# A change to a kernel

A Trainium2 kernel in Tile. Each change is traced through the code before it is run; then its result is given, and at the end why.

## The inputs

From the reference program:

~~~python
D_MODEL = 1024
BATCH = 1
SEQ = 256
DEPTH = 2
HEAD_DIM = 64
A_HEADS = 4
A_KEY_DIM = 64
A_VAL_DIM = 64
A_CHUNK = 16
B_CHANNELS = 256
B_KERNEL = 31
C_HEADS = 4
C_PATTERNS = ((128, 1), (512, 4), (2048, 16))
C_BLOCK = 64
D_HEADS = 4
D_KV_HEADS = 2
D_HALF_WINDOW = 128
ROPE_THETA = 500000.0
ROPE_DIM = HEAD_DIM // 4
FFN_DIM = 2816
N_EXPERTS = 8
TOP_K = 2
EXPERT_DIM = 3584
MOE_BLOCK = 128
A_WIDTH = A_HEADS * A_VAL_DIM
B_WIDTH = B_CHANNELS
C_WIDTH = C_HEADS * HEAD_DIM
D_WIDTH = D_HEADS * HEAD_DIM
MIX_WIDTH = A_WIDTH + B_WIDTH + C_WIDTH + D_WIDTH
IN_SIZES = (A_HEADS * A_KEY_DIM, A_HEADS * A_KEY_DIM, A_HEADS * A_KEY_DIM, A_WIDTH, A_WIDTH,
            B_CHANNELS, B_CHANNELS,
            C_WIDTH, C_WIDTH, C_WIDTH,
            D_WIDTH, D_KV_HEADS * HEAD_DIM, D_KV_HEADS * HEAD_DIM)
IN_WIDTH = sum(IN_SIZES)
DEEPNORM_ALPHA = (2 * DEPTH) ** 0.25
DEEPNORM_BETA = (8 * DEPTH) ** -0.25
LN_EPS = 1e-5
RMS_EPS = 1e-6
NEG_INF = -1e30
def setup_inputs(seed: int = 0) -> dict:
    key = jax.random.key(seed)
    ks = jax.random.split(key, 24)
    nrm = lambda k, shape, scale: jax.random.normal(k, shape, jnp.float32) * scale
    n_dense = (DEPTH + 1) // 2
    n_moe = DEPTH // 2
    return {
        "x": nrm(ks[0], (BATCH, SEQ, D_MODEL), 1.0),
        "c": nrm(ks[1], (BATCH, D_MODEL), 1.0),
        "positions": jnp.broadcast_to(jnp.arange(SEQ, dtype=jnp.int32), (BATCH, SEQ)),
        "w_ada": nrm(ks[2], (DEPTH, D_MODEL, 6 * D_MODEL), 0.1 * D_MODEL ** -0.5),
        "b_ada": nrm(ks[3], (DEPTH, 6 * D_MODEL), 0.01),
        "w_in": nrm(ks[4], (DEPTH, D_MODEL, IN_WIDTH), D_MODEL ** -0.5),
        "w_out": nrm(ks[5], (DEPTH, MIX_WIDTH, D_MODEL), DEEPNORM_BETA * MIX_WIDTH ** -0.5),
        "a_lower_bound": nrm(ks[6], (DEPTH, A_HEADS * A_KEY_DIM), 0.5),
        "a_norm_w": 1.0 + nrm(ks[7], (DEPTH, A_VAL_DIM), 0.02),
        "b_conv_w": nrm(ks[8], (DEPTH, B_KERNEL, B_CHANNELS), B_KERNEL ** -0.5),
        "b_conv_b": nrm(ks[9], (DEPTH, B_CHANNELS), 0.02),
        "b_norm_w": 1.0 + nrm(ks[10], (DEPTH, B_CHANNELS), 0.02),
        "b_norm_b": nrm(ks[11], (DEPTH, B_CHANNELS), 0.02),
        "d_sink": nrm(ks[12], (DEPTH, D_HEADS), 1.0),
        "ln_w": 1.0 + nrm(ks[13], (DEPTH, 2, D_MODEL), 0.02),
        "ln_b": nrm(ks[14], (DEPTH, 2, D_MODEL), 0.02),
        "ffn_w_up": nrm(ks[15], (n_dense, D_MODEL, 2 * FFN_DIM), D_MODEL ** -0.5),
        "ffn_w_down": nrm(ks[16], (n_dense, FFN_DIM, D_MODEL), DEEPNORM_BETA * FFN_DIM ** -0.5),
        "moe_router": nrm(ks[17], (n_moe, D_MODEL, N_EXPERTS), D_MODEL ** -0.5),
        "moe_w_up": nrm(ks[18], (n_moe, N_EXPERTS, D_MODEL, 2 * EXPERT_DIM), D_MODEL ** -0.5),
        "moe_w_down": nrm(ks[19], (n_moe, N_EXPERTS, EXPERT_DIM, D_MODEL), DEEPNORM_BETA * EXPERT_DIM ** -0.5),
    }
def setup_inputs(seed=0):
    import zlib
    import numpy as np
    out = dict(_drawn_inputs(seed))
    spreads = {}
    factors = {'b_ada': 3.317,
     'a_lower_bound': 4.691,
     'a_norm_w': 23.037,
     'b_conv_b': 4.759,
     'b_norm_w': 23.973,
     'b_norm_b': 8.0,
     'd_sink': 70.593}
    for name, (base, spread) in spreads.items():
        noise = np.random.default_rng([zlib.crc32(name.encode()), seed]).standard_normal(out[name].shape)
        drawn = base * np.exp(spread * noise) if base else spread * noise
        out[name] = __import__('jax').numpy.asarray(drawn.astype(out[name].dtype))
    for name, factor in factors.items():
        out[name] = (out[name] * factor).astype(out[name].dtype)
    return out
~~~

## The kernel

This version passes the check below. Parts that the changes do not touch are left out, as marked.

~~~python
import math
from contextlib import ExitStack
import numpy as np
import concourse.bass as bass
from concourse import mybir
F32 = mybir.dt.float32
F32R = mybir.dt.float32r
I32 = mybir.dt.int32
U32 = mybir.dt.uint32
U8 = mybir.dt.uint8
AF = mybir.ActivationFunctionType
ALU = mybir.AluOpType
AX = mybir.AxisListType
P = 128
S = 256
NB = S // P
D = 1024
KD = D // P
DEPTH = 2
NH = 4
HD = 64
# ... lines 22 to 27 left out
NE = 8
EDIM = 3584
FB = 256
NFB = FFN // FB
NEB = EDIM // FB
ALPHA = (2 * DEPTH) ** 0.25
LN_EPS = 1e-5
RMS_EPS = 1e-6
NEG = -1e30
RING = 8
RAW = 4
KS = ((4, 5, 0, 1, 6, 7, 2, 3), (4, 5, 2, 3, 0, 1, 6, 7))
TAIL = 4
AHEAD = 1
HOLD = 3
PAIRS = 6
ORDER = ("0513a24bcaacacacbbcabaabfcfbffff", "01a54a32cabcaabacbcacbabffcfa")
# ... lines 45 to 58 stand in the diff
    mult = (d <= 64).astype(np.int64) + (t[:, None] % 4 == t[None, :] % 4) + (t[:, None] % 16 == t[None, :] % 16)
    with np.errstate(divide="ignore"):
        bias_c = np.where(mult > 0, 8.0 * np.log(np.maximum(mult, 1)), 8.0 * NEG).astype(np.float32)
    bias_d = np.where(d <= 128, 0.0, 8.0 * NEG).astype(np.float32)
    bias = np.stack([bias_c, bias_d]).reshape(2, NB, P, S).transpose(2, 0, 1, 3)
    s, u = np.meshgrid(np.arange(P), np.arange(P), indexing="ij")
    masks = []
    for h in LEVELS:
        same = (s // (2 * h)) == (u // (2 * h))
        masks.append(same & (s // h % 2 != u // h % 2))
    masks.append(s == u)
    masks = np.stack(masks, axis=1).astype(np.float32)
    inv = (np.float64(THETA) ** (-np.arange(HR) * (2.0 / ROPE))).astype(np.float32)
    small = np.zeros((P, SMALL), np.float32)
    small[:, 0:P] = np.eye(P)
    small[:, P:2 * P] = s < u
    small[:, 2 * P:3 * P] = 1.0
    small[:, 3 * P:4 * P] = np.arange(P)
    small[:, 4 * P:4 * P + HR] = inv
# ... lines 78 to 83 stand in the diff
        "k_bias": np.ascontiguousarray(bias),
        "k_masks": np.ascontiguousarray(masks),
        "k_small": small,
    }
def lay_out(i):
    n = {k: np.asarray(v) for k, v in i.items()}
    o = {}
    o["x"] = n["x"].reshape(S, D)
    o["c"] = n["c"].reshape(1, D)
    o["pos"] = n["positions"].reshape(NB, P).T
# ... lines 94 to 100 left out
    order = np.concatenate([z, aq, ai, cq, ck, dq, dk, dv, cv, ag, bv, bg])
# ... lines 102 to 113 left out
    def up(w, nb):
        lead = w.shape[:-2]
        w = w.reshape(*lead, 2, 4, P, 2, nb, FB)
        k = len(lead)
        return w.transpose(*range(k), k + 4, k, k + 2, k + 1, k + 3, k + 5)
# ... lines 119 to 126 left out
def trunk(tc, a, dbg=None):
    nc = tc.nc
    ctx = ExitStack()
    V, A, T, G = nc.vector, nc.scalar, nc.tensor, nc.gpsimd
    const = ctx.enter_context(tc.tile_pool(name="const", bufs=1))
    base = ctx.enter_context(tc.tile_pool(name="base", bufs=1))
    sml = ctx.enter_context(tc.tile_pool(name="sml", bufs=2))
# ... lines 134 to 136 left out
        if dbg is not None and name in dbg:
            nc.gpsimd.dma_start(a[name], ap)
    def bank(tag):
        return psm.tile([P, 512], F32, name=tag, bufs=count[tag])
# ... lines 141 to 143 left out
    work = mix.enter_context(tc.tile_pool(name="mix", bufs=1))
    count = {"pa": 2, "pb": 1, "pc": 1, "wp": 4, "hT": 4, "qS": 2, "FL": 2, "qk": 2, "qT": 2, "att": 2, "attT": 2,
             "aff": 2}
    def s4(name, tag, dt=F32):
        return work.tile([P, 1024], dt, name=name, tag=tag, bufs=count.get(tag, 1))
    def s2(name, tag):
        return work.tile([P, 512], F32, name=name, tag=tag, bufs=count.get(tag, 1))
    def s1(name, dt=F32):
        return base.tile([P, 256], dt, name=name, tag="k1", bufs=8)
    lo_, hi_ = slice(0, HD), slice(HD, P)
    sc = work.tile([P, D], F32, name="sc")
    nc.scalar.dma_start(sc, a["c"].to_broadcast([P, D]))
    small = const.tile([P, SMALL], F32, name="small")
    nc.scalar.dma_start(small, a["k_small"])
# ... lines 158 to 163 stand in the diff
    x = const.tile([P, NB, D], F32, name="x")
    nc.scalar.dma_start(x, a["x"].rearrange("(b p) d -> p b d", p=P))
    lnc = const.tile([P, DEPTH, 2, 2, KD], F32, name="lnc")
    lbr = work.tile([P, DEPTH, NH], F32, name="lbr")
    mraw = s4("mraw", "FL")[:, 0:(len(LEVELS) + 1) * P].rearrange("p (m t) -> p m t", t=P)
    conv = work.tile([P, DEPTH, 2, CONV + 3], F32, name="conv")
    anw = work.tile([P, DEPTH, HD], F32, name="anw")
    pos = work.tile([P, NB], I32, name="pos")
    bias = work.tile([P, 2, NB, S], F32, name="bias")
# ... lines 173 to 183 left out
    def split_w(src, name):
        return halves(load_w(src, name), name)
    def load_w(src, name):
        w = raw(name)
        nc.sync.dma_start(w, src)
        return w
    held = []
    def halves(w, name, at=None):
        out = []
# ... lines 193 to 199 stand in the diff
                split(pair[:, 0], pair[:, 1], wj)
            out.append((pair[:, 0], pair[:, 1]))
        return out
    def mm3(ps, xh, xl, wh, wl, first, last):
        T.matmul(ps, xh, wh, start=first, stop=False)
        T.matmul(ps, xh, wl, start=False, stop=False)
        T.matmul(ps, xl, wh, start=False, stop=last)
    def split(h, lo, src):
        A.copy(h, src)
        return V.tensor_sub(lo, src, h.bitcast(F32))
# ... lines 210 to 212 left out
        V.tensor_scalar(ve, v, eps, None, op0=ALU.add)
        V.tensor_scalar(y.bitcast(U32), ve.bitcast(U32), 1, None, op0=ALU.logical_shift_right)
# ... lines 215 to 223 left out
        for _ in range(3):
# ... lines 225 to 231 left out
    def affine(name, ps, q, cw, cb, n=P, act=False, into=None):
# ... lines 233 to 242 left out
        ps = bank("pa")
# ... lines 244 to 269 left out
        for _ in range(n):
            next(ada, None)
    def gate_rows(l, piece, c):
        last = (l, piece) == (DEPTH - 1, 5)
# ... lines 274 to 317 left out
    def rotary_tables():
        pf = sml.tile([P, NB], F32, name="posf")
# ... lines 320 to 329 left out
        c2 = float((np.array([2 * math.pi - c1], np.float32).view(np.uint32) & np.uint32(0xFFFFF000)).view(np.float32)[0])
# ... lines 331 to 341 left out
    for j, rows in enumerate((lo_, hi_)):
# ... lines 343 to 366 left out
    def mixer(l, hT, meanwhile):
# ... lines 368 to 374 left out
        def tokens(chunk, out):
            ac = acc2()
# ... lines 377 to 383 left out
        def channels(chunk):
            ac = [acc2() for _ in range(2)]
            ps = [ac[c // 2][c % 2][:, 0:S] for c in range(4)]
            for k, (wh, wl) in weights(chunk):
                xh, xl = [t[:, k % 4] for t in hT[k // 4]]
# ... lines 389 to 437 left out
        for what in ORDER[l]:
# ... lines 439 to 448 left out
        for what in "abc":
# ... lines 450 to 452 left out
    def project_out(l, yT):
        accs = [acc2() for _ in range(NB)]
# ... lines 455 to 457 left out
        def step(k, b, w, hs=range(2)):
            wh, wl = w
# ... lines 460 to 463 left out
        ws = {}
# ... lines 465 to 514 left out
        ps = [products(b, U, W) for b in range(NB)]
# ... lines 516 to 539 left out
        for rows, sb, tb in ((lo_, 0, 1), (hi_, 1, 0)):
# ... lines 541 to 567 left out
        ps = bank("pc")[:, 0:S]
# ... lines 569 to 582 left out
        ps = bank("pa").rearrange("p (b n) -> p b n", b=NB)
# ... lines 584 to 594 left out
        ps = bank("pa").rearrange("p (j t) -> p j t", j=2)
# ... lines 596 to 601 left out
    def group_cd(l, qk, vc, put):
# ... lines 603 to 632 left out
        for g in range(2):
            y = s2("ycd", "ycd").rearrange("p (b n) -> p b n", b=NB)
            for b in range(NB):
                ls = sml.tile([P, NH], F32, name="ls")
                pairs = (((0, 2), (1, 3)), ((0, 1), (2, 3)))[g]
                ac = acc2()
                pT = []
                for i, pair in enumerate(pairs):
                    hs = slice(pair[0], pair[1] + 1, pair[1] - pair[0])
                    ps = ac[i].rearrange("p (h t) -> p h t", h=2)
                    for j, h in enumerate(pair):
                        ti, qc, kc, rows, _ = heads[4 * g + h]
# ... lines 645 to 666 left out
                    yield
                po = bank("pb")
                for i, pair in enumerate(pairs):
                    for j, h in enumerate(pair):
                        for sb in range(NB):
                            T.matmul(po[:, h * HD:(h + 1) * HD], pT[i][:, (2 * j + sb) * P:(2 * j + sb + 1) * P],
                                     heads[4 * g + h][4](sb), start=sb == 0, stop=sb == NB - 1)
                V.reciprocal(ls, ls)
                V.tensor_mul(y[:, b].rearrange("p (h d) -> p h d", h=NH), po[:, 0:256].rearrange("p (h d) -> p h d", h=NH),
# ... lines 676 to 700 stand in the diff
            n = slice(512 * h, 512 * h + 512)
            for j in range(2):
                wh, wl = wd[j]
                mm3(ac[h], gh[:, j], gl[:, j], wh[:, n], wl[:, n], first and j == 0, last and j == 1)
    def up_weights(src):
        for q in range(2):
            yield from split_w(src[q], "wup")
    def ffn(hT):
        accs = [acc2() for _ in range(NB)]
        rows = [lambda k, tb=slice(b * P, (b + 1) * P): [t[:, k % 4, tb] for t in hT[k // 4]] for b in range(NB)]
        def downs(f, gs):
            wd = split_w(a["f_dn"][f], "fdn")
            for b in range(NB):
                glu_down(accs[b], gs[b], wd, f == 0, f == NFB - 1)
        prev = None
        for f in range(NFB):
            gs = glu_up(up_weights(a["f_up"][f]), *rows)
            if prev is not None:
                downs(f - 1, prev)
            prev = gs
            feed(FEED[f])
            if f == 5:
# ... lines 723 to 758 stand in the diff
        nc.sync.dma_start(ring[n % RING], a["m_up"][e, f, i] if i < 2 else a["m_dn"][e, f])
    def start_fetching():
        for i in range(RING):
            ring.append(raw("ring") if i < RAW else work.tile([P, 2048], F32, name="rawb", bufs=RING - RAW))
            fetch(i)
    def moe(xn, cw, cb, g2):
        lg = sml.tile([P, NB, NE], F32, name="lg")
        of = const.tile([P, 4 * NB, NE], F32, name="of")
        ind, gate, rank = [of[:, NB * j:NB * j + NB] for j in range(3)]
        V.tensor_copy(of[:, 4 * NB - 1], slots[:, 0:NE])
        tops = []
        for b in range(NB):
# ... lines 771 to 785 left out
            tops.append((top, o2))
        show("d_lg", lg)
        ps = bank("pc")
        T.matmul(ps[:, 0:NE], tri, ind[:, 0], start=True, stop=True)
        T.matmul(ps[:, 8:16], ones, ind[:, 0], start=True, stop=False)
        T.matmul(ps[:, 8:16], tri, ind[:, 1], start=False, stop=True)
        T.matmul(ps[:, 16:24], ones, ind[:, 0], start=True, stop=False)
        T.matmul(ps[:, 16:24], ones, ind[:, 1], start=False, stop=True)
        V.tensor_copy(of[:, 2 * NB:3 * NB + 1], ps[:, 0:24].rearrange("p (b e) -> p b e", e=NE))
# ... lines 795 to 802 stand in the diff
                V.tensor_sub(d[:, 0:1], top[:, 0:1], top[:, 1:2])
                V.tensor_sub(d[:, 1:2], top[:, 1:2], top[:, 0:1])
                A.activation(d, d, AF.Sigmoid)
                for j in range(2):
                    V.tensor_scalar(o2[:, j], o2[:, j], d[:, j:j + 1], None, op0=ALU.mult)
                V.tensor_add(gate[:, b], o2[:, 0], o2[:, 1])
        pairs.extend(work.tile([P, 2, 1024], F32R, name=f"pair{i}") for i in range(PAIRS))
        accs = [acc2() for _ in range(2)]
# ... lines 811 to 822 stand in the diff
            V.scalar_tensor_tensor(key, of[:, 3 * NB], float(NE), prior, op0=ALU.mult, op1=ALU.add)
            big = s1("big").rearrange("p (m e) -> p m e", e=NE)
            V.tensor_tensor(big[:, 0:NE], key[:, None, :].to_broadcast([P, NE, NE]), key[:, :, None].to_broadcast([P, NE, NE]), op=ALU.is_gt)
            place_ = sml.tile([P, NE], F32, name="place")
            V.tensor_reduce(place_, big[:, 0:NE], axis=AX.X, op=ALU.add)
            one = s1("one")[:, 0:NE * NE].rearrange("p (m e) -> p m e", e=NE)
            V.tensor_tensor(one, turns[:, :, None].to_broadcast([P, NE, NE]), place_[:, None, :].to_broadcast([P, NE, NE]), op=ALU.is_equal)
            for h in range(2):
                o = of[:, 4 * h:4 * h + 4]
                big = s1("big").rearrange("p (j m e) -> p j m e", j=4, e=NE)
                V.tensor_mul(big, o[:, :, None, :].to_broadcast([P, 4, NE, NE]), one[:, None].to_broadcast([P, 4, NE, NE]))
                V.tensor_reduce(inT[:, 4 * h:4 * h + 4], big, axis=AX.X, op=ALU.add)
# ... lines 835 to 843 stand in the diff
            return [[t[:, j + b, q:q + 1] for b in range(NB)] for j in ((4 if r else 2) * NB, 0, NB)]
        def rows(q, r, n, xe, xr, tag="pc"):
            rank, ind, _ = of_turn(q, r)
            sel = work.tile([P, NB, P], F32, name="sel")
            for b in range(NB):
                V.tensor_scalar(sel[:, b, 0:n], slots[:, 0:n], rank[b], ind[b], op0=ALU.is_equal, op1=ALU.mult)
            yield
            for h in range(2):
                ps = bank(tag)
                for k in range(4):
                    kk = 4 * h + k
                    for b in range(NB):
                        T.matmul(ps[:, k * n:(k + 1) * n], xn[b][:, kk * P:(kk + 1) * P], sel[:, b, 0:n], start=b == 0, stop=b == NB - 1)
                yield from LAG
                t = affine("xef", ps, h, cw, cb, n, into=None if xr is None else xr[:, 4 * h:4 * h + 4].rearrange("p k t -> p (k t)"))
                if xe is not None:
                    split(*[xe[:, 4 * h:4 * h + 4, :, j] for j in range(2)], t[:, 0:4 * n].rearrange("p (k t) -> p k t", k=4))
# ... lines 861 to 872 stand in the diff
            yield
            ps = bank("pc").rearrange("p (k t) -> p k t", k=4)
            for b in range(NB):
# ... lines 876 to 936 stand in the diff
                while queue and next(queue[0], queue) is queue:
                    queue.pop(0)
# ... lines 939 to 1012 stand in the diff
            ys = [work.tile([P, 512], F32, name="y_e", bufs=2) for _ in range(2)]
            for q in range(2):
                V.tensor_mul(ys[q], ac[q], g2[:, 512 * q:512 * q + 512])
            mv = sml.tile([P, NB, 2], F32, name="bn_mv2")
            for b in range(NB):
                st = sml.tile([P, 2, 6], F32, name="bn_st")
                for q in range(2):
                    n = slice(512 * q, 512 * q + 512)
                    ps = bank("pa")
                    T.matmul(ps, pT[:, b], ys[q], start=True, stop=True)
                    V.tensor_add(x[:, b, n], x[:, b, n], ps)
                    V.bn_stats(st[:, q], x[:, b, n])
                V.bn_aggr(mv[:, b], st)
            r = rsqrt(mv[:, :, 1], LN_EPS, NB)
            for b in range(NB):
                for q in range(2):
                    n = slice(512 * q, 512 * q + 512)
# ... lines 1030 to 1095 stand in the diff
        for _ in back(0, 0, P, pTs[0]):
            pass
# ... lines 1098 to 1125 stand in the diff
        last = {}
        for q in range(2):
            if l == 0:
                feed(4)
                cw, cb = mods[0, 1], mods[0, 0]
            for b in range(NB):
                last[q, b] = to_T(src[b], b, q, hT, cw, cb, act=l > 0)
            if l == q == 0:
                early = load_w(a["w_in"][0, 0, 0], "win")
# ... lines 1135 to 1143 left out
        if l == 1:
            g2 = gate_rows(1, 5, mods[1, 5])
        accs = project_out(l, yT)
        cw, cb = ln_cols(l, 0, mods[l, 4], mods[l, 3])
        ys = accs
        xn = []
        if l == 0:
            hT = halves_T("hTf")
            for b in range(NB):
                t, done = normalise(b, *residual(b, ys[b], g1))
                xn.append(t)
                last = [to_T(t, b, q, hT, cw, cb) for q in range(2)]
            held.extend([done] + [last[0]] * HOLD)
        else:
            st = [residual(b, ys[b], g1) for b in range(NB)]
            mix.close()
            work = ctx.enter_context(tc.tile_pool(name="moe", bufs=1))
            count = {"pa": 2, "pb": 1, "pc": 1, "qk": 1, "qT": 2, "aff": 2}
# ... lines 1162 to 1166 left out
        if l == 0:
            accs = ffn(hT)
            g2 = mods["gate"]
# ... lines 1170 to 1190 left out
~~~

## The check

Each version is built for the chip and then run in the instruction-level simulator with its race detector on. The run must end, and the outputs must be finite and agree with the reference within bounds. A version can fail by a data race, a semaphore race, a deadlock, NaN or inf, wrong values, a read of memory that it has not written, or a refusal by the build. The simulator fills memory that was never written with NaN and refuses most reads of bytes that still belong to an earlier tile. Tile gives a tile its slot at its first write; tiles of one tag take their slots in the order in which the code first writes them, while other ready work may be reordered; a deadlock over slots is found when the kernel is built.

## Change 1, to the kernel above

~~~diff
--- before.py
+++ after.py
@@ -45,14 +45,15 @@
 LAG = (None,)
 PROJ = (1, 0)
 FEED = (2, 2, 2, 3, 3, 3, 3, 3, 3, 3, 0)
+QD = 32
 PACKED = 4 * P + HR
-PLACES = PACKED + HD + P
+FOLD4 = PACKED + HD + P
+PLACES = FOLD4 + QD + P
 SMALL = PLACES + 2 * NE
 LEVELS = (1, 2, 4, 8, 16, 32)
-TURNS = (0, 3, 4, 1, 7, 6, 5, 2)
-HEAVY = TURNS.index(1)
-LIGHT = 3
-SHARES = ((4, 3, 3, 2, 2), (3, 3, 3, 2, 1, 2), (3, 3, 3, 2, 1, 2))
+TURNS = (0, 7, 1, 6, 2, 5, 3, 4)
+SEGMENTS = ((0, 1), (2, 3), (4, 5), (6,), (7,))
+LEAD = (4, 0, 0)
 def shape_constants():
     t = np.arange(S)
     d = np.abs(t[:, None] - t[None, :])
@@ -78,6 +79,8 @@
     place = np.arange(P) % HD
     small[:, PACKED:PACKED + HD] = place[:, None] == np.arange(HD)
     small[:, PACKED + HD:PACKED + HD + P] = place - np.arange(P)
+    small[:, FOLD4:FOLD4 + QD] = (np.arange(P) % QD)[:, None] == np.arange(QD)
+    small[:, FOLD4 + QD:FOLD4 + QD + P] = np.arange(P) % QD
     small[:, PLACES:PLACES + NE] = TURNS
     small[:, PLACES + NE:] = [NE * S * 2] + [-e for e in range(1, NE)]
     return {
@@ -158,6 +161,7 @@
     ident, tri, ones = small[:, 0:P], small[:, P:2 * P], small[:, 2 * P:3 * P]
     slots, inv = small[:, 3 * P:4 * P], small[:, 4 * P:4 * P + HR]
     fold, place = small[:, PACKED:PACKED + HD], small[:, PACKED + HD:PACKED + HD + P]
+    fold4, slots4 = small[:, FOLD4:FOLD4 + QD], small[:, FOLD4 + QD:FOLD4 + QD + P]
     turns, prior = small[:, PLACES:PLACES + NE], small[:, PLACES + NE:PLACES + 2 * NE]
     bac = const.tile([P, DEPTH, 6, KD], F32, name="bac")
     nc.scalar.dma_start(bac, a["b_ada_c"])
@@ -193,7 +197,8 @@
         for j in range(2):
             wj = w[:, 1024 * j:1024 * j + 1024]
             if at is not None:
-                pair = pairs[(2 * at + j) % PAIRS]
+                pair = pairs[taken[0] % PAIRS]
+                taken[0] += 1
             else:
                 pair = work.tile([P, 2, 1024], F32R, name=f"{name}{j}", tag="wp", bufs=count["wp"])
             with tc.issue_after(held.pop(0).ins) if held else ExitStack():
@@ -676,25 +681,33 @@
                              ls[:, :, None].to_broadcast([P, NH, HD]))
             show(f"d_y{'cd'[g]}{l}", y)
             put(4 + 2 * g, y)
-    def glu_up(ws, *rows, into=None):
+    def glu_up(ws, *rows):
         ps = [bank("pa") for _ in rows]
         for i, w in enumerate(ws):
             for k in (2 * i, 2 * i + 1):
                 wh, wl = [t[:, 512 * (k % 2):512 * (k % 2) + 512] for t in w]
                 for p, x_ in zip(ps, rows):
                     mm3(p, *x_(k), wh, wl, k == 0, k == KD - 1)
-        out = []
-        for p in ps:
-            g = s1("g_act")
-            A.activation(g, p[:, 0:FB], AF.Silu)
-            V.tensor_mul(g, g, p[:, FB:2 * FB])
-            ps2 = bank("pb")
-            for j in range(2):
-                T.transpose(ps2[:, j * P:(j + 1) * P], g[:, j * P:(j + 1) * P], ident)
-            gh, gl = into or [s1(n, F32R).rearrange("p (j t) -> p j t", j=2) for n in ("g_h", "g_l")]
-            split(gh, gl, ps2[:, 0:FB].rearrange("p (j t) -> p j t", j=2))
-            out.append((gh, gl))
-        return out
+        return [glu_finish(glu_gate(p)) for p in ps]
+    def glu_gate(p):
+        g = s1("g_act")
+        A.activation(g, p[:, 0:FB], AF.Silu)
+        V.tensor_mul(g, g, p[:, FB:2 * FB])
+        return g
+    def glu_products(ws, x_):
+        p = bank("pa")
+        for i, w in enumerate(ws):
+            for k in (2 * i, 2 * i + 1):
+                wh, wl = [t[:, 512 * (k % 2):512 * (k % 2) + 512] for t in w]
+                mm3(p, *x_(k), wh, wl, k == 0, k == KD - 1)
+        return glu_gate(p)
+    def glu_finish(g):
+        ps2 = bank("pb")
+        for j in range(2):
+            T.transpose(ps2[:, j * P:(j + 1) * P], g[:, j * P:(j + 1) * P], ident)
+        gh, gl = [s1(n, F32R).rearrange("p (j t) -> p j t", j=2) for n in ("g_h", "g_l")]
+        split(gh, gl, ps2[:, 0:FB].rearrange("p (j t) -> p j t", j=2))
+        return gh, gl
     def glu_down(ac, g, wd, first, last):
         gh, gl = g
         for h in range(2):
@@ -723,36 +736,25 @@
                 mods["gate"] = gate_rows(0, 5, mods[0, 5])
         downs(NFB - 1, prev)
         return accs
-    def in_turn(q):
-        return [(q, g, i) for f in range(NEB + 1) for g, i in ((f, 0), (f, 1), (f - 1, 2)) if 0 <= g < NEB]
-    def together():
-        out, f = [], 0
-        for m, share in enumerate(SHARES):
-            g = 0
-            for j, n in enumerate(share):
-                out += [(m, "ups", f + j)] if j < len(share) - 1 else []
-                out += [(m, "first", 0)] if j == 0 else []
-                for _ in range(n):
-                    out.append((m, "light", g))
-                    g += 1
-                    if 0 < j < len(share) - 1 and _ == 0:
-                        out.append((m, "downs", f + j - 1))
-                    if j == len(share) - 2 and _ == n - 1:
-                        out.append((m, "downs", f + j))
-            f += len(share) - 1
-            out += [(m, "flush", 0)] + [(m, "end", g) for g in range(NEB)]
-        return out
-    def parts_together():
-        for m, what, f in together():
-            q = HEAVY if what in ("ups", "downs") else HEAVY + 1 + m
-            if what in ("ups", "light"):
-                yield from ((q, f, 0), (q, f, 1))
-            elif what in ("downs", "end"):
-                yield q, f, 2
-    GROUP = slice(3 * NEB * HEAVY, 3 * NEB * (HEAVY + LIGHT + 1))
-    plan = [p for q in range(NE) for p in in_turn(q)]
-    plan[GROUP] = parts_together()
-    ring, pairs, who = [], [], []
+    def parts_in(order):
+        for k in range(len(order) + 2):
+            if k < len(order):
+                yield from ((*order[k], i) for i in range(2))
+            if k >= 2:
+                yield (*order[k - 2], 2)
+    def blocks_of(q):
+        return [(q, f) for f in range(NEB)]
+    def merged(g):
+        h, lt = SEGMENTS[g]
+        n = NEB - LEAD[g]
+        at = [((f - LEAD[g] + 1) / n, 1, h, f) for f in range(LEAD[g], NEB)] + [((f + 0.9) / NEB, 0, lt, f) for f in range(NEB)]
+        return blocks_of(h)[:LEAD[g]] + [(q, f) for _, _, q, f in sorted(at)]
+    def in_pieces(g):
+        return [p for q in SEGMENTS[g] for p in parts_in(blocks_of(q))]
+    plan = []
+    for g, turns_ in enumerate(SEGMENTS):
+        plan += parts_in(merged(g)) if len(turns_) == 2 else in_pieces(g)
+    ring, pairs, who, taken = [], [], [], [0]
     def fetch(n):
         q, f, i = plan[n]
         e = who[q] if q else 0
@@ -795,8 +797,6 @@
         cnt = const.tile([P, 3, NE], I32, name="cnt")
         flag = const.tile([P, 2, NE], F32, name="flag")
         V.tensor_scalar(flag[:, 0], of[:, 3 * NB], HD + 0.5, None, op0=ALU.is_lt)
-        V.tensor_copy(cnt[:, 0], of[:, 3 * NB])
-        counts = [nc.values_load(cnt[0:1, 0, 0:1], min_val=0, max_val=S)]
         def gates():
             for b, (top, o2) in enumerate(tops):
                 d = sml.tile([P, 2], F32, name="topd")
@@ -811,12 +811,12 @@
         def columns(t, n, at=0):
             return t[:, at:at + KD * n * 2].rearrange("p (k t j) -> p k t j", k=KD, j=2)
         xes = [work.tile([P, KD * P * 2], F32R, name=f"xe{i}") for i in range(2)]
-        xo = []
+        xrs = [work.tile([P, KD, P], F32, name=f"xr{i}") for i in range(2)]
+        xls = [work.tile([P, KD, QD], F32, name=f"xl{i}") for i in range(2)]
+        xov = work.tile([P, KD, QD], F32, name="xov")
         pTs = [work.tile([P, NB, P], F32, name=f"pT{i}") for i in range(2)]
-        po = work.tile([P, NB, P], F32, name="pTo")
-        xrs = [work.tile([P, KD, P], F32, name=f"xr{i}") for i in range(2)]
-        xov = work.tile([P, KD, HD], F32, name="xov")
-        xl = [work.tile([P, KD, HD], F32, name=f"xl{i}") for i in range(2)]
+        pTl = [work.tile([P, NB, P], F32, name=f"pTl{i}") for i in range(2)]
+        pTo = work.tile([P, NB, P], F32, name="pTo")
         inT = const.tile([P, 5 * NB, NE], F32, name="inT")
         def take_turns():
             key = sml.tile([P, NE], F32, name="key")
@@ -835,9 +835,16 @@
             V.tensor_scalar(inT[:, 4 * NB:5 * NB], inT[:, 2 * NB:3 * NB], float(-P), None, op0=ALU.add)
             V.tensor_copy(cnt[:, 1:3], inT[:, 3 * NB:3 * NB + 2])
             V.tensor_scalar(flag[:, 1], inT[:, 3 * NB], HD + 0.5, None, op0=ALU.is_lt)
-            V.tensor_scalar(key[:, 0:1], inT[:, 3 * NB, HEAVY + LIGHT:HEAVY + LIGHT + 1], HD + 0.5, None, op0=ALU.is_gt)
-            V.tensor_scalar(key[:, 1:2], inT[:, 3 * NB, HEAVY:HEAVY + 1], P + HD + 0.5, None, op0=ALU.is_gt)
-            V.tensor_add(cnt[:, 0, 1:2], key[:, 0:1], key[:, 1:2])
+            n = len(LEAD)
+            ns = inT[:, 3 * NB, 0:2 * n].rearrange("p (s j) -> p s j", j=2)
+            kind = sml.tile([P, 4, n], F32, name="kind")
+            V.tensor_scalar(kind[:, 0], ns[:, :, 0], P + 0.5, 1.0, op0=ALU.is_gt, op1=ALU.add)
+            V.tensor_scalar(kind[:, 1], ns[:, :, 0], HD + 0.5, None, op0=ALU.is_gt)
+            V.tensor_scalar(kind[:, 2], ns[:, :, 0], P + QD + 0.5, None, op0=ALU.is_lt)
+            V.tensor_scalar(kind[:, 3], ns[:, :, 1], QD + 0.5, None, op0=ALU.is_lt)
+            V.tensor_mul(kind[:, 0:2], kind[:, 0:2], kind[:, 2:4])
+            V.tensor_mul(kind[:, 0], kind[:, 0], kind[:, 1])
+            V.tensor_copy(cnt[:, 0, 0:n], kind[:, 0])
             who.extend(nc.values_load(cnt[0:1, 2, q:q + 1], engines=[mybir.EngineType.SP], min_val=0, max_val=NE - 1) for q in range(NE))
         def of_turn(q, r):
             t = inT if q or r else of
@@ -861,12 +868,14 @@
         def back(q, r, n, pT):
             rank, _, gate = of_turn(q, r)
             ids = slots
-            if r == 0 or n < P:
+            if n == QD:
+                ids = slots4
+            elif r == 0 or n < P:
                 ids = s1("ids")[:, 0:P]
-            if r == 0:
-                V.scalar_tensor_tensor(ids, place, flag[:, min(q, 1), q:q + 1], slots, op0=ALU.mult, op1=ALU.add)
-            elif n < P:
-                V.tensor_add(ids, place, slots)
+                if r == 0:
+                    V.scalar_tensor_tensor(ids, place, flag[:, min(q, 1), q:q + 1], slots, op0=ALU.mult, op1=ALU.add)
+                else:
+                    V.tensor_add(ids, place, slots)
             wgt = work.tile([P, NB, P], F32, name="wgt")
             for b in range(NB):
                 V.tensor_scalar(wgt[:, b], ids, rank[b], gate[b], op0=ALU.is_equal, op1=ALU.mult)
@@ -876,61 +885,87 @@
                 T.transpose(ps[:, b], wgt[:, b], ident)
             yield from LAG
             V.tensor_copy(pT, ps[:, 0:NB])
-        def scatter(*sums):
+        def scatter(ac, pT, lies=lambda h: slice(0, P)):
             for h in range(2):
                 n = slice(512 * h, 512 * h + 512)
-                ys = []
-                for ac, _ in sums:
-                    y = work.tile([P, 512], F32, name="y_e", bufs=2)
-                    V.tensor_mul(y, ac[h], g2[:, n])
-                    ys.append(y)
+                p = lies(h)
+                y = work.tile([P, 512], F32, name="y_e", bufs=2)
+                V.tensor_mul(y[p], ac[h][p], g2[p, n])
                 yield
                 for b in range(NB):
                     ps = bank("pc")
-                    for i, (y, (_, pT)) in enumerate(zip(ys, sums)):
-                        T.matmul(ps, pT[:, b], y, start=i == 0, stop=i == len(sums) - 1)
+                    T.matmul(ps, pT[p, b], y[p], start=True, stop=True)
                     yield from LAG
                     V.tensor_add(x[:, b, n], x[:, b, n], ps)
-        def pair_sums(ws, xr):
+        def half_of(over):
+            return lambda h: slice(HD * (h ^ over), HD * (h ^ over) + HD)
+        def tiled_sums(n, ws, xr):
             ps = bank("pa")
+            m = P // n
             for k in range(KD):
-                i = k % 2
-                T.matmul(ps[HD * i:HD * i + HD], xr[:, k, 0:HD], ws[k // 4][:, 512 * (k % 4):512 * (k % 4) + 512],
-                         start=k < 2, stop=k >= KD - 2)
+                i = k % m
+                T.matmul(ps[n * i:n * i + n], xr[:, k, 0:n], ws[k // 4][:, 512 * (k % 4):512 * (k % 4) + 512],
+                         start=k < m, stop=k >= KD - m)
             s = s2("pk", "aff")
             A.copy(s, ps)
             return s
-        def pair_gate(s, g):
-            pf = bank("pb")[:, 0:4 * HD].rearrange("p (c t) -> p c t", c=4)
+        def tiled_gate(n, s):
+            pf = bank("pb")[:, 0:4 * n].rearrange("p (c t) -> p c t", c=4)
             for c in range(4):
-                T.matmul(pf[:, c], s[:, c * P:(c + 1) * P], fold, start=True, stop=True)
+                T.matmul(pf[:, c], s[:, c * P:(c + 1) * P], fold if n == HD else fold4, start=True, stop=True)
+            g = s1("pk_g")[:, 0:2 * n].rearrange("p (j t) -> p j t", j=2)
             A.activation(g, pf[:, 0:2], AF.Silu)
             V.tensor_mul(g, g, pf[:, 2:4])
-        def pair_g(s):
-            g = s1("pk_g")[:, 0:2 * HD].rearrange("p (j t) -> p j t", j=2)
-            pair_gate(s, g)
             return g
-        def pair_down(ac, g, wd, first, last):
+        def tiled_down(n, ac, over, g, wd, first, last):
             for h in range(2):
                 for j in range(2):
-                    T.matmul(ac[h][HD * j:HD * j + HD], g[:, j], wd[:, D * j + 512 * h:D * j + 512 * h + 512],
+                    i = j if n == HD else 2 * (h ^ over) + j
+                    T.matmul(ac[h][n * i:n * i + n], g[:, j], wd[:, D * j + 512 * h:D * j + 512 * h + 512],
                              start=first, stop=last)
-        def full_up(ws, xe):
-            return glu_up(ws, lambda k: (xe[:, k, :, 0], xe[:, k, :, 1]))[0]
         def split_part(q, f, i):
             n = plan.index((q, f, i))
-            return ahead[n] if n in ahead else halves(ring[n % RING], "wup" if i < 2 else "mdn", n)
-        def raw_part(q, f, i):
-            return ring[plan.index((q, f, i)) % RING]
+            return ahead[n] if n in ahead else halves(ring[n % RING], "wup" if i < 2 else "mdn", True)
         def over_with(q, f, i):
             n = plan.index((q, f, i))
             if n + RING < len(plan):
                 fetch(n + RING)
-        def parts_of(q, main, over):
-            out = [(main, columns(xes[q % 2], P) if main == P else xrs[q % 2], accs[q % 2])]
-            if over:
-                out.append((over, columns(xo[-1], P) if over == P else xov, accs[1 - q % 2]))
+        def used(q, f, which, parts, do):
+            pairs_ = [w for i in which for w in split_part(q, f, i)] if any(p[0] == P for p in parts) else None
+            tiled = any(p[0] < P for p in parts)
+            if not tiled:
+                for i in which:
+                    over_with(q, f, i)
+            tiles = [ring[plan.index((q, f, i)) % RING] for i in which]
+            out = [do(p, pairs_ if p[0] == P else tiles) for p in parts]
+            if tiled:
+                for i in which:
+                    over_with(q, f, i)
             return out
+        def segment(order, parts, early=lambda q, f: False):
+            taken[0] = 2 * AHEAD
+            ups, gs = {}, {}
+            def up(p, ws):
+                return glu_products(ws, lambda k: (p[1][:, k, :, 0], p[1][:, k, :, 1])) if p[0] == P else tiled_sums(p[0], ws, p[1])
+            for k in range(len(order) + 2):
+                if k < len(order):
+                    q, f = order[k]
+                    while early(q, f):
+                        tick()
+                    ups[k] = used(q, f, (0, 1), parts[q], up)
+                if 1 <= k <= len(order):
+                    q, f = order[k - 1]
+                    gs[k - 1] = [glu_finish(u) if p[0] == P else tiled_gate(p[0], u) for p, u in zip(parts[q], ups.pop(k - 1))]
+                if k >= 2:
+                    q, f = order[k - 2]
+                    of_part = {id(p): g for p, g in zip(parts[q], gs.pop(k - 2))}
+                    def down(p, ws):
+                        if p[0] == P:
+                            glu_down(p[2], of_part[id(p)], ws, f == 0, f == NEB - 1)
+                        else:
+                            tiled_down(p[0], p[2], p[3], of_part[id(p)], ws[0], f == 0, f == NEB - 1)
+                    used(q, f, (2,), parts[q], down)
+                tick(2)
         queue = []
         def tick(n=1):
             for _ in range(n):
@@ -939,74 +974,61 @@
         def drain():
             while queue:
                 tick()
-        def prepare(q, tag="pc"):
-            yield from rows(q, 0, P, columns(xes[q % 2], P), xrs[q % 2], tag)
-            yield from back(q, 0, P, pTs[q % 2])
-        def prepare_over(q, over):
-            yield from rows(q, 1, over, *((columns(xo[-1], P), None) if over == P else (None, xov)))
-            yield from back(q, 1, over, po)
-        def prepare_group():
-            yield from prepare_over(HEAVY, HD)
-            yield from rows(HEAVY + 1, 0, HD, None, xl[0])
-        def used(q, f, which, parts, do):
-            pairs_ = [w for i in which for w in split_part(q, f, i)] if any(n == P for n, *_ in parts) else None
-            both = any(n < P for n, *_ in parts)
-            if not both:
-                for i in which:
-                    over_with(q, f, i)
-            tiles = [raw_part(q, f, i) for i in which]
-            out = [do(p, pairs_ if p[0] == P else tiles) for p in parts]
-            if both:
-                for i in which:
-                    over_with(q, f, i)
-            return out
-        def up_sums(q, f, parts):
-            return used(q, f, (0, 1), parts, lambda p, ws: full_up(ws, p[1]) if p[0] == P else pair_sums(ws, p[1]))
-        def ups(q, f, parts):
-            return [g if n == P else pair_g(g) for (n, _, _), g in zip(parts, up_sums(q, f, parts))]
-        def downs(q, f, gs, parts, first=None, last=None):
-            first, last = [f == g if v is None else v for v, g in ((first, 0), (last, NEB - 1))]
-            of_part = {id(p): g for p, g in zip(parts, gs)}
-            def do(p, ws):
-                if p[0] == P:
-                    glu_down(p[2], of_part[id(p)], ws, first, last)
+        def prepare(q, i, tag="pc"):
+            yield from rows(q, 0, P, columns(xes[i], P), xrs[i], tag)
+            yield from back(q, 0, P, pTs[i])
+        def prepare_over(q):
+            yield from rows(q, 1, QD, None, xov)
+            yield from back(q, 1, QD, pTo)
+        def prepare_few(g):
+            yield from rows(SEGMENTS[g][1], 0, QD, None, xls[g % 2])
+            yield from back(SEGMENTS[g][1], 0, QD, pTl[g % 2])
+        def prepare_segment(g):
+            if g < len(SEGMENTS):
+                yield from prepare(SEGMENTS[g][0], g % 2)
+                if len(SEGMENTS[g]) == 2:
+                    yield from prepare_few(g)
+        def pending(g):
+            return scatter(accs[g % 2], pTs[g % 2])
+        def pair(g, over):
+            h, lt = SEGMENTS[g]
+            i = g % 2
+            if over:
+                queue.append(prepare_over(h))
+                drain()
+            queue.append(pending(g - 1) if g else prepare_few(g))
+            first = queue[0]
+            queue.append(prepare_segment(g + 1))
+            parts = {h: [(P, columns(xes[i], P), accs[i], 0)], lt: [(QD, xls[i], accs[1 - i], 0)]}
+            if over:
+                parts[h].append((QD, xov, accs[1 - i], 1))
+            segment(merged(g), parts, lambda q, f: q == lt and first in queue)
+            queue.append(scatter(accs[1 - i], pTl[i], half_of(0)))
+            if over:
+                queue.append(scatter(accs[1 - i], pTo, half_of(1)))
+            drain()
+        def alone(q, g, main, over, before, after):
+            i = g % 2
+            parts = [(main, columns(xes[i], P) if main == P else xrs[i], accs[i], 0)]
+            queue.extend(before)
+            if over:
+                drain()
+                if over == P:
+                    xo = columns(work.tile([P, KD * P * 2], F32R, name="xo", tag="xo"), P)
+                    queue.append(rows(q, 1, P, xo, None))
                 else:
-                    pair_down(p[2], of_part[id(p)], ws[0], first, last)
-            used(q, f, (2,), parts, do)
-        def expert(q, main, over):
-            if over == P:
-                xo.append(work.tile([P, KD * P * 2], F32R, name="xo", tag="big", bufs=1))
-            parts = parts_of(q, main, over)
+                    xo = work.tile([P, KD, HD], F32, name="xo64", tag="xo")
+                    queue.append(rows(q, 1, HD, None, xo))
+                queue.append(back(q, 1, over, pTo))
+                drain()
+                parts.append((over, xo, accs[1 - i], 0))
+            queue.extend(after)
+            segment(blocks_of(q), {q: parts})
             if over:
-                queue.append(prepare_over(q, over))
-                drain()
-            prev = None
-            for f in range(NEB):
-                gs = ups(q, f, parts)
-                if f == 0:
-                    if q:
-                        queue.append(scatter((accs[1 - q % 2], pTs[1 - q % 2])))
-                        if over:
-                            drain()
-                    if q + 1 < NE:
-                        queue.append(prepare(q + 1))
-                        if q + 1 == HEAVY and not over:
-                            queue.append(prepare_group())
-                tick()
-                if prev is not None:
-                    downs(q, f - 1, prev, parts)
-                    tick()
-                prev = gs
-            downs(q, NEB - 1, prev, parts)
-            if over:
-                queue.append(scatter((accs[1 - q % 2], po)))
-                if q + 1 == HEAVY:
-                    queue.append(prepare_group())
+                queue.append(scatter(accs[1 - i], pTo))
             drain()
-            if q + 1 == NE:
-                finish()
         def finish():
-            ac, pT = accs[1 - NE % 2], pTs[1 - NE % 2]
+            ac, pT = [t[(len(SEGMENTS) - 1) % 2] for t in (accs, pTs)]
             ln = ring[len(plan) % RING].rearrange("p (r d) -> p r d", r=2)
             for r in range(2):
                 nc.sync.dma_start(ln[:, r], a["ln"][1, 1, r:r + 1, :].to_broadcast([P, D]))
@@ -1030,66 +1052,38 @@
                     V.scalar_tensor_tensor(x[:, b, n], x[:, b, n], mv[:, b, 0:1], ln[:, 0, n], op0=ALU.subtract, op1=ALU.mult)
                     V.scalar_tensor_tensor(x[:, b, n], x[:, b, n], r[:, b:b + 1], ln[:, 1, n], op0=ALU.mult, op1=ALU.add)
                     (nc.sync if q else nc.scalar).dma_start(a["out"][b * P:(b + 1) * P, n], x[:, b, n])
-        def group(main, over):
-            q = HEAVY
-            other = accs[1 - q % 2], pTs[1 - q % 2]
-            parts = parts_of(q, main, over)
-            gl = work.tile([P, 2 * NEB, HD], F32, name="gl", tag="big", bufs=1)
-            ends = [sum(len(s) - 1 for s in SHARES[:m]) for m in range(LIGHT + 1)]
-            gs, later = {}, []
-            def resume():
-                for do in later:
-                    do()
-                later.clear()
-            for m, what, f in together():
-                if what == "ups":
-                    gs[f] = up_sums(q, f, parts)
-                    resume()
-                    def pair_gs(f=f):
-                        gs[f] = [g if n == P else pair_g(g) for (n, _, _), g in zip(parts, gs[f])]
-                    later.append(pair_gs)
-                elif what == "first":
-                    queue.append(scatter(other))
-                    if over:
-                        drain()
-                    queue.append(back(q + 1 + m, 0, HD, other[1]))
-                    if m + 1 < LIGHT:
-                        queue.append(rows(q + 2 + m, 0, HD, None, xl[(m + 1) % 2]))
-                elif what == "light":
-                    s = up_sums(q + 1 + m, f, [(HD, xl[m % 2], None)])[0]
-                    resume()
-                    later.append(lambda s=s, g=gl[:, 2 * f:2 * f + 2]: pair_gate(s, g))
-                elif what == "downs":
-                    if f == ends[m + 1] - 1:
-                        resume()
-                    downs(q, f, gs.pop(f), parts, f == ends[m], f == ends[m + 1] - 1)
-                    if f == ends[m + 1] - 1:
-                        drain()
-                        queue.append(scatter((accs[q % 2], pTs[q % 2]), *([(other[0], po)] if over else [])))
-                        tick(2)
-                elif what == "flush":
-                    resume()
-                    drain()
-                    if m + 1 == LIGHT and q + LIGHT + 1 < NE:
-                        queue.append(prepare(q + LIGHT + 1))
-                else:
-                    downs(q + 1 + m, f, [gl[:, 2 * f:2 * f + 2]], [(HD, None, other[0])])
-                tick()
-            drain()
-        def any_expert(q, n):
+        def any_turn(q, g, n, before, after):
             most = S if not q else min(S, 2 * S // TURNS[q])
-            one_of([(P + HD, P, P), (P, P, HD), (HD, P, 0), (0, HD, 0)], q, n, most)
-        def one_of(kinds, q, n, most):
+            one_of([(P + HD, P, P), (P, P, HD), (HD, P, 0), (0, HD, 0)], q, g, n, most, before, after)
+        def one_of(kinds, q, g, n, most, before, after):
             (over_, *how), rest = kinds[0], kinds[1:]
-            if not rest:
-                expert(q, *how)
-            elif most <= over_:
-                one_of(rest, q, n, most)
+            if not rest or most > over_:
+                if not rest:
+                    alone(q, g, *how, before(), after())
+                    return
+                with tc.If(n > over_) as c:
+                    alone(q, g, *how, before(), after())
+                with c.Else():
+                    one_of(rest, q, g, n, most, before, after)
             else:
-                with tc.If(n > over_) as c:
-                    expert(q, *how)
-                with c.Else():
-                    one_of(rest, q, n, most)
+                one_of(rest, q, g, n, most, before, after)
+        def count(q):
+            return nc.values_load(cnt[0:1, 1, q:q + 1], min_val=0, max_val=S)
+        def apart(g):
+            h, lt = SEGMENTS[g]
+            start = 2 * 3 * NEB * g
+            here = slice(start, start + 2 * 3 * NEB)
+            kept, plan[here] = plan[here], in_pieces(g)
+            for n in range(start, start + RING):
+                if plan[n] != kept[n - start]:
+                    fetch(n)
+            any_turn(h, g, count(h), lambda: [pending(g - 1)] if g else [], lambda: [])
+            for _ in pending(g):
+                pass
+            for _ in prepare(lt, g % 2):
+                pass
+            any_turn(lt, g, count(lt), lambda: [], lambda: [prepare_segment(g + 1)])
+            plan[here] = kept
         for _ in rows(0, 0, P, columns(xes[0], P), xrs[0], "pa"):
             pass
         gates()
@@ -1098,28 +1092,22 @@
         ahead = {}
         ahead.update({n: split_part(*plan[n]) for n in range(AHEAD)})
         take_turns()
-        any_expert(0, counts[0])
-        counts += [nc.values_load(cnt[0:1, 1, q:q + 1], min_val=0, max_val=S) for q in range(1, NE)]
-        apart = nc.values_load(cnt[0:1, 0, 1:2], min_val=0, max_val=2)
-        for q in range(1, HEAVY):
-            any_expert(q, counts[q])
-        with tc.If(apart > 0) as c:
-            kept, plan[GROUP] = plan[GROUP], [p for j in range(LIGHT + 1) for p in in_turn(HEAVY + j)]
-            for n in range(GROUP.start, GROUP.start + RING):
-                fetch(n)
-            for q in range(HEAVY, HEAVY + LIGHT + 1):
-                any_expert(q, counts[q])
-            plan[GROUP] = kept
-        with c.Else():
-            with tc.If(counts[HEAVY] > P) as d:
-                group(P, HD)
-            with d.Else():
-                with tc.If(counts[HEAVY] > HD) as d:
-                    group(P, 0)
-                with d.Else():
-                    group(HD, 0)
-        for q in range(HEAVY + LIGHT + 1, NE):
-            any_expert(q, counts[q])
+        kind = [nc.values_load(cnt[0:1, 0, 0:1], min_val=0, max_val=2)]
+        for g, turns_ in enumerate(SEGMENTS):
+            if len(turns_) == 2:
+                with tc.If(kind[g] > 1) as c:
+                    pair(g, True)
+                with c.Else():
+                    with tc.If(kind[g] > 0) as c2:
+                        pair(g, False)
+                    with c2.Else():
+                        apart(g)
+            else:
+                any_turn(turns_[0], g, counts[turns_[0]], lambda: [pending(g - 1)], lambda: [prepare_segment(g + 1)])
+            if g == 0:
+                kind += [nc.values_load(cnt[0:1, 0, i:i + 1], min_val=0, max_val=2) for i in range(1, len(LEAD))]
+                counts = {t[0]: count(t[0]) for t in SEGMENTS if len(t) == 1}
+        finish()
     src = [x[:, b] for b in range(NB)]
     for l in range(DEPTH):
         hT = halves_T(f"hT{l}")
~~~

### Trace

1. Hunks in diff order.
 - Constants: `QD`, `FOLD4`, `SEGMENTS`, `LEAD`, `TURNS`; `small` grows by 160 columns.
 - `halves` indexes `pairs` by `taken`.
 - `glu_up` is split into gate, products and finish (banks "pa", "pb", tag "k1").
 - The plan is rebuilt (`merged`, `in_pieces`, `ring`).
 - `cnt[:, 0]` now holds `kind`.
 - `xls`, `xov`, `pTl` are resized or added.
 - `back` gains `slots4`; `scatter` takes partition ranges; the tiled functions take `n`.
 - `segment`, `pair`, `alone`, `apart` replace `expert` and `group`; `finish` moves out.

2. Constants. `small[:, FOLD4:FOLD4 + QD]` is [128,32], `slots4` is 128 wide, and `PLACES` follows at FOLD4+160. No overlap. `small` arrives whole by one DMA, so both new views are written before any read.

3. Space. `xl` was 2×2048 bytes and `xls` is 2×1024; `xov` falls from 2048 to 1024. `pTl` adds 2048, `small` adds 640. The "big" tag (8192) becomes "xo" (8192). While the `moe` pool is open the net is about -384 plus a small `kind` tile, so space closes there; beside the `mix` pool `small` and `kind` only add.

4. Plan and ring. `merged(0)` starts with four blocks of turn 0, so the first eight parts are (0,0,0),(0,0,1),(0,1,0),(0,1,1),(0,2,0),(0,2,1),(0,0,2),(0,3,0). All have q=0, so `who[q] if q else 0` reads no empty list. A pair segment has 28 blocks, 84 parts; `start = 2 * 3 * NEB * g` gives 0, 84, 168. The total is 336.
 Does consumption follow fetch order? `segment` uses ups k and then downs k-2, exactly as `parts_in`. `over_with` fetches n+8 after the split, or after the raw reads when a part is tiled. In `apart`, slots whose plan differs are fetched again, and the parts past its end come from the next segment's plan. Every branch leaves the same ring contents. `finish` takes `ring[336 % 8]`, slot 0, whose last part, 328, is consumed by then.

5. Pairs. `ahead` splits part 0 into pairs 0 and 1; `taken[0] = 2 * AHEAD` starts each segment at 2. Two up parts take four pairs and a down part takes two, six in all, matching `PAIRS`. These are fixed tiles, so reuse is an ordinary write-after-read dependence. At k=2 the up takes 2..5 in turn and the down takes 0,1, last read by up 1. No cycle.

6. `kind`. `ns` reads turns 0..5 as (heavy, light), agreeing with `SEGMENTS`. Heavy 140 and light 20 give 2·1 and 1·1, product 2. Heavy 100 gives 1; heavy 170 or light 40 gives 0. So `pair` runs only for 64 < heavy ≤ 160 and light ≤ 32, and over rows number at most 32. Turn 0 stays expert 0 through `prior`. Removing `V.tensor_copy(cnt[:, 0], of[:, 3 * NB])` orphans no printed read: counts come from `cnt[0:1, 1, q]`.

7. Tiled up, n=32. m=4: k=0..3 start in partitions 0, 32, 64, 96, and k=4..7 add and stop. Each start clears only its own quadrant; the Trainium skill's PSUM page gives the zero region as bank × quadrants written. Output starts 0/32/64/96 are the column tiles it names as legal. `fold4` then sums p mod 32 into [128,32] for four c, each a single start/stop matmul. Correct.

8. Tiled down. `i = 2 * (h ^ over) + j`. Light (over=0): bank h=0 gets quadrants 0,1, bank h=1 gets 2,3. The over part (over=1) gets the opposite halves. Could light's start wipe over's sums in the shared bank? The quadrants are disjoint, so no. `half_of` reads 64·(h^over), the same halves. `pTl`, built from `slots4`, repeats each slot every 32 partitions, so contraction over 64 partitions sums both j halves once. With `over` false the unused half is never read. `y[p]` and `g2[p, n]` start in the same quadrant.

9. Row tiles. The h=0 scatter contracts partitions 0..63 and h=1 64..127, both into "pc", which has one buffer. Can they overlap? Each write needs the earlier "pc" tile released by `V.tensor_add`, so no.

10. Accumulator hand-over. `accs[1 - i]` is read by `pending(g - 1)` and restarted by light. For g≥1 `LEAD` is 0, light keys (f+0.9)/14 precede heavy (f+1)/14, and `early` ticks until `first` leaves the queue. So pending is traced before anything restarts the bank. For g=0 `first` is `prepare_few(0)`, so `xls[0]` is written before light reads it; `pTl[0]` is finished too. Later `xls` and `pTl` come from `prepare_segment`, drained in the preceding segment on all branches.

11. `apart`. Heavy runs, `pending(g)` scatters it, `prepare(lt, g % 2)` refills the same set, light runs into `accs[i]`. Limits for turns 1, 3, 5 are 73, 85, 102, so light there never has an over part. Afterwards `pending(g)` means `accs[i]`, `pTs[i]`, as after `pair`. `finish` uses index 4 % 2 = 0, the set of segment 4. `alone` with main HD writes all 128 partitions (two 64-column tiles), matching the `flag` placement.

12. Names. `def count(q)` is local to `moe`; `bank`, `s2` and `halves` use the outer dict. Lines 771-785 are left out, and no printed line of `moe` indexes the dict. `pair` in `halves` is its own local.

13. Slots of "aff", 2 buffers. At block k, s_k is written while s_{k-1} awaits `tiled_gate`: two live. In a segment's ticks `affine` writes into the `xr` it is given, so it takes no "aff" slot beside an s. Closes.

14. Slots of "k1", 8 buffers. In `pair` with over, when pk_g of k-1 is written, live tiles are g_k, gh, gl, pk of k-1 and gh, gl, pk of k-2: seven. In `alone` with (P, P), two g per block: when the first gl of k-1 is written, g_k twice, the other g of k-1, four of k-2, gh and gl make nine. Is that a deadlock at build? The blocked write is the `tensor_sub` to gl. The second finish's transposes need "pb", held by the first split, so they wait too.
 The downs of k-2 release four slots. They need only gh/gl of k-2, pairs 0,1 and accumulators, none of which depend on the blocked gl. They are not first writes of "k1", so as other ready work they may be scheduled ahead. After that four slots are free, enough for gl, gh_b and gl_b. No cycle, though in strict code order it would be one.

15. Control flow. `before()` and `after()` create fresh generators per branch, `plan[here]` is restored, every `Else` follows its `If`. `values_load` inside an `If` reads `cnt`, written in `take_turns`.

16. Weighing. No fault was established. The riskiest point is step 14's ninth slot, relieved by `used(q, f, (2,), parts[q], down)` of block k-2, which depends on nothing that waits. The riskiest new data access is two sums sharing one accumulator bank, closed by `i = 2 * (h ^ over) + j` with `half_of`. The forecast is a pass, with a slot deadlock as the main remaining doubt.

Verdict before the run: it passes the check (chance of passing: 75 in 100).

### Result

The version passed the check.

## Why change 1 passed

A near version read memory that it had not written, or went out of bounds:

~~~text
RuntimeError: Attempt to read data for sbuf tensor xl0_5281 (id: 758) accessed memory that's potentially conflicting with
  - qT1_4177 (line 151, 
~~~

From that version to this one:

~~~diff
--- before.py
+++ after.py
@@ -943,5 +943,5 @@
                     over_with(q, f, i)
             return out
-        def segment(order, parts, until=None):
+        def segment(order, parts, early=lambda q, f: False):
             taken[0] = 2 * AHEAD
             ups, gs = {}, {}
@@ -951,4 +951,6 @@
                 if k < len(order):
                     q, f = order[k]
+                    while early(q, f):
+                        tick()
                     ups[k] = used(q, f, (0, 1), parts[q], up)
                 if 1 <= k <= len(order):
@@ -957,6 +959,4 @@
                 if k >= 2:
                     q, f = order[k - 2]
-                    if (q, f) == until:
-                        drain()
                     of_part = {id(p): g for p, g in zip(parts[q], gs.pop(k - 2))}
                     def down(p, ws):
@@ -981,10 +981,12 @@
             yield from rows(q, 1, QD, None, xov)
             yield from back(q, 1, QD, pTo)
+        def prepare_few(g):
+            yield from rows(SEGMENTS[g][1], 0, QD, None, xls[g % 2])
+            yield from back(SEGMENTS[g][1], 0, QD, pTl[g % 2])
         def prepare_segment(g):
             if g < len(SEGMENTS):
                 yield from prepare(SEGMENTS[g][0], g % 2)
                 if len(SEGMENTS[g]) == 2:
-                    yield from rows(SEGMENTS[g][1], 0, QD, None, xls[g % 2])
-                    yield from back(SEGMENTS[g][1], 0, QD, pTl[g % 2])
+                    yield from prepare_few(g)
         def pending(g):
             return scatter(accs[g % 2], pTs[g % 2])
@@ -995,11 +997,11 @@
                 queue.append(prepare_over(h))
                 drain()
-            if g:
-                queue.append(pending(g - 1))
+            queue.append(pending(g - 1) if g else prepare_few(g))
+            first = queue[0]
             queue.append(prepare_segment(g + 1))
             parts = {h: [(P, columns(xes[i], P), accs[i], 0)], lt: [(QD, xls[i], accs[1 - i], 0)]}
             if over:
                 parts[h].append((QD, xov, accs[1 - i], 1))
-            segment(merged(g), parts)
+            segment(merged(g), parts, lambda q, f: q == lt and first in queue)
             queue.append(scatter(accs[1 - i], pTl[i], half_of(0)))
             if over:
~~~

The easiest place to break was the light expert of segment 0. Before any segment runs, the code gathers only turn 0 (`rows(0, 0, P, columns(xes[0], P), xrs[0], "pa")` and `back(0, 0, P, pTs[0])`). `prepare_segment(g + 1)` starts at segment 1, so nothing there fills `xls[0]` or `pTl[0]` for turn 1, the light one of `SEGMENTS[0]`. The passing version queues that work with `queue.append(pending(g - 1) if g else prepare_few(g))`. `while early(q, f):` then ticks until this generator has left the queue before the first light block is traced. `merged(0)` puts that block at index 4: key 0.9/14 against 1/10 for heavy block 4.

The near version had only `if g:` with `pending(g - 1)`, so the tiled matmuls of turn 1 read an unwritten `xl0`. Its message names that read and the earlier tile `qT1_4177`, whose bytes were still there. The rule, written before read, is the check's and the message shows it.

For g of 1 or 2 the same wait puts the scatter of `accs[1 - i]` into the trace before light restarts those banks. Without it, the order would hang on how far the ticks had got (not run). With over rows, `2 * (h ^ over) + j` keeps both sums in separate quadrants.

On a chip. No chip run of this version is shown, and a pass in the simulator leaves that open.

The trace in hindsight. The forecast was right. Step 10 decided it: it saw that `first` is `prepare_few(0)`, "so `xls[0]` is written before light reads it", exactly what the near version lacked. Step 16 ranked other risks higher.

Step 5 is false as a general statement: "At k=2 the up takes 2..5 in turn and the down takes 0,1" holds in segment 0, where part 0 comes from `ahead`. In a later full-width `alone` segment the up takes 4, 5, 0, 1 and the down 2, 3. Step 14 repeats "pairs 0,1"; the reuse argument stands.

The nine-slot count of step 14 is right; the build settles its doubt, since every branch is built. Step 13 rests on the left-out body of `affine`, step 12 partly on left-out lines.

To carry over. When a pipeline is regrouped so that each group prepares the next, check who fills every buffer of the first group. Check also that lazily ticked preparation and hand-over work is forced to finish before the first block that uses those buffers.
